# A change to a kernel

A Trainium2 kernel in Tile. Each change is traced through the code before it is run; then its result is given, and at the end why.

## The inputs

From the reference program:

~~~python
D_MODEL = 1024
BATCH = 1
SEQ = 2048
DEPTH = 1
PLE_DIM = 256
EPS = 1e-6
GM_WIDTH = 512
GM_GROUPS = 8
GM_CHUNK = 128
HG_HEADS = 4
HG_KEY = 128
HG_VAL = 128
HG_CHUNK = 64
HG_KW = HG_HEADS * HG_KEY
HG_VW = HG_HEADS * HG_VAL
IN_SPLITS = [GM_WIDTH, GM_WIDTH, HG_KW, HG_KW, HG_VW, HG_VW, D_MODEL, D_MODEL]
IN_COLS = sum(IN_SPLITS)
N_GROUPS = 4
EXP_PER_GROUP = 8
N_EXPERTS = N_GROUPS * EXP_PER_GROUP
TOP_K = 2
D_EXPERT = 512
MOE_BLOCK = 128
kernel_name = "hybrid_gmlp_hgrn2_hmoe_block"
_drawn_inputs = setup_inputs
def setup_inputs(seed: int = 0) -> dict:
    key = jax.random.key(seed)
    ks = jax.random.split(key, 24)
    def nrm(k, shape, scale):
        return jax.random.normal(k, shape, jnp.float32) * scale
    def gain(k, shape):
        return 1.0 + 0.05 * jax.random.normal(k, shape, jnp.float32)
    L = DEPTH
    return {
        "x": nrm(ks[0], (BATCH, SEQ, D_MODEL), 1.0),
        "p": nrm(ks[1], (DEPTH, BATCH, SEQ, PLE_DIM), 1.0),
        "g_mix": gain(ks[2], (L, D_MODEL)),
        "w_in": nrm(ks[3], (L, D_MODEL, IN_COLS), D_MODEL ** -0.5),
        "gm_ln_g": gain(ks[4], (L, GM_WIDTH)),
        "gm_ln_b": nrm(ks[5], (L, GM_WIDTH), 0.02),
        "gm_w_sp": nrm(ks[6], (L, GM_GROUPS, GM_CHUNK, GM_CHUNK), 0.1 * GM_CHUNK ** -0.5),
        "gm_b_sp": gain(ks[7], (L, GM_GROUPS, GM_CHUNK)),
        "w_up_a": nrm(ks[8], (L, GM_WIDTH, D_MODEL), GM_WIDTH ** -0.5),
        "hg_lb_param": gain(ks[9], (L + 1, HG_KW)),
        "hg_norm_g": gain(ks[10], (L, HG_VW)),
        "w_up_b": nrm(ks[11], (L, HG_VW, D_MODEL), HG_VW ** -0.5),
        "w_out": nrm(ks[12], (L, D_MODEL, D_MODEL), D_MODEL ** -0.5),
        "g_ffn": gain(ks[13], (L, D_MODEL)),
        "w_grp": nrm(ks[14], (L, D_MODEL, N_GROUPS), D_MODEL ** -0.5),
        "w_exp": nrm(ks[15], (L, D_MODEL, N_EXPERTS), D_MODEL ** -0.5),
        "w1": nrm(ks[16], (L, N_EXPERTS, D_MODEL, D_EXPERT), D_MODEL ** -0.5),
        "w3": nrm(ks[17], (L, N_EXPERTS, D_MODEL, D_EXPERT), D_MODEL ** -0.5),
        "w2": nrm(ks[18], (L, N_EXPERTS, D_EXPERT, D_MODEL), D_EXPERT ** -0.5),
        "g_ple": gain(ks[19], (L, D_MODEL)),
        "w_pg": nrm(ks[20], (L, D_MODEL, D_MODEL), D_MODEL ** -0.5),
        "w_ple": nrm(ks[21], (L, PLE_DIM, D_MODEL), PLE_DIM ** -0.5),
        "g_final": gain(ks[22], (D_MODEL,)),
    }
def setup_inputs(seed=0):
    import zlib
    import numpy as np
    out = dict(_drawn_inputs(seed))
    spreads = {}
    factors = {'gm_ln_g': 26.176, 'gm_ln_b': 42.9, 'hg_lb_param': 21.832, 'g_ple': 6.708}
    for name, (base, spread) in spreads.items():
        noise = np.random.default_rng([zlib.crc32(name.encode()), seed]).standard_normal(out[name].shape)
        drawn = base * np.exp(spread * noise) if base else spread * noise
        out[name] = __import__('jax').numpy.asarray(drawn.astype(out[name].dtype))
    for name, factor in factors.items():
        out[name] = (out[name] * factor).astype(out[name].dtype)
    return out
~~~

## The kernel

This version passes the check below. Parts that the changes do not touch are left out, as marked.

~~~python
from contextlib import ExitStack
import concourse.bass as bass
import concourse.tile as tile
from concourse import mybir
from concourse._compat import with_exitstack
from concourse.masks import make_identity
F32 = mybir.dt.float32
F32R = mybir.dt.float32r
BF16 = mybir.dt.bfloat16
I32 = mybir.dt.int32
U32 = mybir.dt.uint32
U8 = mybir.dt.uint8
AF = mybir.ActivationFunctionType
OP = mybir.AluOpType
AX = mybir.AxisListType
SYNC = mybir.DependencyInfo(mybir.DependencyClass.Sync, mybir.DependencyReason.DATA)
NOSYNC = mybir.DependencyInfo(mybir.DependencyClass.NoSync, mybir.DependencyReason.DATA)
PSUM = bass.MemoryType.PSUM
DRAM = bass.MemoryType.DRAM
T = 2048
D = 1024
KT = D // 128
NT = T // 128
TB = 512
NB = T // TB
MB = TB // 128
GW = 512
HW = 512
NH = 4
PLE = 256
NG = 4
EPG = 8
NE = 32
DE = 512
EPS = 1e-6
BIG = 1e30
# ... lines 37 to 48 stand in the diff
LASTP = 2
POOLK = 7,
CUTS = 0, 512, 768, 1024
XB = 6
PB = 5
SB = 3
STEPS = "load+30 product+00 add+20 r add+21 r turn+20 product+01 sigmoid-11 squares+20 squares+21 mult-11 r plus-11 r squares-10 squares-11 sigmoid+00 hi+20 hi+21 r r r lo+20 r lo+21 r r mult+00 r plus+00 r store-20"
LAST1 = "product+00 product+01 product+02 sigmoid-11 r r r r r r r r r r r r store-20 mult-11 plus-11 squares-10 squares-11 scale-10 store-10 sigmoid+00 mult+00 plus+00 sigmoid+01 mult+01 plus+01"
LAST2 = "squares-10 gain-10 some-11 part-10 sigmoid-12 mult-12 plus-12 some-12 root-10 ends-10"
PGE = 3
FIRST = "load+00 W3 load+10 load+20 w0 w1 P0 w2 P1 w3 P2 w4 P3 w5 P4 P5 sig P6 add+00 add+01 turn+00 hi+00 lo+00 hi+01 lo+01 P7 w6 w7 product+00 add+10 add+11 turn+10 squares+00 squares+01 squares+10 squares+11 add+20 add+21 both hi+10 lo+10 hi+11 lo+11 product+01 turn+20 sigmoid+00 hi+20 lo+20 hi+21 lo+21 mult+00 plus+00 squares+20 squares+21 load+30 gfin"
POOLG = 3
FILL = "HHHHFFFFFFFFF"
def bcast_rows(ap, n, parts=128):
    return bass.AP(tensor=ap.tensor, offset=ap.offset, ap=[[0, parts], [1, n]])
def token_rows(vec, tv, pgrp):
    vec.tensor_single_scalar(tv, tv, 1, op=OP.arith_shift_right)
    vec.tensor_scalar(tv, tv, 4.0, pgrp, op0=OP.mult, op1=OP.add)
@with_exitstack
def tile_hybrid_block(ctx: ExitStack, tc: tile.TileContext, a, out):
    nc = tc.nc
    vec, act, pool, pe = nc.vector, nc.scalar, nc.gpsimd, nc.tensor
# ... lines 71 to 74 left out
    const = ctx.enter_context(tc.tile_pool(name="const", bufs=1))
    dram = ctx.enter_context(tc.tile_pool(name="dram", bufs=1, space=DRAM))
    h2_d = dram.tile([T * 4, D // 4], F32, name="h2_d")
    tab_d = dram.tile([(T + 128) * NE, 1], I32, name="tab_d")
# ... lines 79 to 83 left out
    def mm():
        return ps_a.tile([128, 512], F32, name="pa")
    def px():
        return ps_b.tile([128, 512], F32, name="pb")
    ident = const.tile([128, 128], F32, name="ident")
# ... lines 89 to 91 left out
    gate = const.tile([128, NT, 2], F32, name="gate")
    counts = const.tile([1, NE], I32, name="counts")
    codes = const.tile([1, NG], I32, name="codes")
    gple = const.tile([128, KT], F32, name="gple")
    pgrp = const.tile([128, 1], F32, name="pgrp")
    plowf = const.tile([128, 1], F32, name="plowf")
    junk = const.tile([128, 512], BF16, name="junk")
    def after(ins, first):
        tc.add_manual_dep(ins.ins, first.ins.name, NOSYNC, reason="order on one engine")
    def in_order(done):
        prev = {}
        for ins in nc.cur_bb.bb.instructions[done:]:
            if ins.engine in prev:
                tc.add_manual_dep(ins, prev[ins.engine].name, NOSYNC, reason="order on one engine")
            prev[ins.engine] = ins
    def rsqrt(y, v, tmp, on_pool=False):
        vec.tensor_scalar(y.bitcast(I32), v.bitcast(I32), -0.5, 1597463007.0, op0=OP.mult, op1=OP.add)
        for _ in range(3):
# ... lines 110 to 118 left out
    def rms_scale(ss, n, pl, on_pool=False):
        rs = pl.tile([128, n], F32, name="rs")
# ... lines 121 to 126 left out
    with ExitStack() as fin, ExitStack() as route_ctx, ExitStack() as moe_ctx:
        mix_ctx = ExitStack()
        t2 = fin.enter_context(tc.tile_pool(name="t2", bufs=1))
        wple = t2.tile([128, 2, D], F32, name="wple")
        pT = t2.tile([128, 2, TB], F32, name="pT")
        pq = route_ctx.enter_context(tc.tile_pool(name="pq", bufs=1))
        mr = route_ctx.enter_context(tc.tile_pool(name="mr", bufs=1))
        rt = route_ctx.enter_context(tc.tile_pool(name="rt", bufs=1))
        sm = route_ctx.enter_context(tc.tile_pool(name="sm", bufs=2))
        wx = route_ctx.enter_context(tc.tile_pool(name="wx", bufs=8))
        r13 = [fin.enter_context(tc.tile_pool(name="r13a", bufs=4, side="right", reuse_waits="tile"))]
        gran = mix_ctx.enter_context(tc.tile_pool(name="gran", bufs=GB, side="right"))
        wraw = mix_ctx.enter_context(tc.tile_pool(name="wraw", bufs=RB, side="right"))
        mc = mix_ctx.enter_context(tc.tile_pool(name="mc", bufs=1, side="right"))
        wk = mix_ctx.enter_context(tc.tile_pool(name="wk", bufs=UB, side="right"))
        C = {}
# ... lines 143 to 148 left out
        def wgran(src, n2, n3):
            raw = wraw.tile([128, n2, n3], F32, name="wraw", tag="wraw")
# ... lines 151 to 161 left out
        def split(src):
            hi = u("hi", F32R)
            act.activation(hi, src, AF.Copy)
            lo = u("lo", F32R)
            vec.tensor_tensor(lo, src, hi.bitcast(F32), op=OP.subtract)
            return hi, lo
        def fm(w, c0, xs):
# ... lines 169 to 171 left out
            for kh in range(n_k // 4):
                hi, lo = wgran(wv[kh][:, :, c0:c0 + 128], 4, 128)
                for k4 in range(4):
                    k = 4 * kh + k4
                    xhi, xlo = xs[k]
# ... lines 177 to 180 left out
        def tm(w, c0, xs, between=None):
# ... lines 182 to 266 left out
            C["gffn"] = gffn = mr.tile([128, D], F32, name="gffn")
# ... lines 268 to 284 left out
            C["before"] = before = mr.tile([128, 128], BF16, name="before")
# ... lines 286 to 315 left out
                    xt = wx.tile([128, TB], F32, name="xt", tag="xt")
# ... lines 317 to 343 left out
            def __init__(self, b, h, it, h_t):
                self.b, self.h, self.it, self.h_t = b, h, it, h_t
                self.hs = slice(h * 128, (h + 1) * 128)
# ... lines 347 to 429 left out
        def gmlp(h_t, ya):
# ... lines 431 to 445 left out
            for m in range(MB):
                st = sm.tile([128, 6], F32, name="st")
# ... lines 448 to 456 left out
            for j in range(4):
                ps = px()
                for m in range(MB):
                    for g in range(2):
                        c0 = (2 * j + g) * 64
                        pe.matmul(ps[64 * g:64 * g + 64, m * 128:(m + 1) * 128], vt[m][:, c0:c0 + 64],
                                  C["wspT"][:, 2 * j + g], start=True, stop=True)
                t1 = u("t1")
# ... lines 465 to 481 left out
        def ple_turn(raw, to):
            for k in range(2):
                pp = px()
                for m in range(MB):
                    pe.transpose(pp[:, m * 128:(m + 1) * 128], raw[:, m, k * 128:(k + 1) * 128], ident)
                vec.tensor_copy(to[:, k], pp)
        def ple_tile(m, turned, o, cols=range(2)):
            for c in cols:
                cs = slice(512 * c, 512 * c + 512)
# ... lines 491 to 494 left out
        def load_x1(b):
            x1 = []
            for m in range(MB):
                r0 = b * TB + m * 128
                hs = []
                for c in range(2):
                    xr = wx.tile([128, TB], F32, name="x1l", tag="xt") if b + 1 == NB else u("x1")
# ... lines 502 to 517 left out
        def column(k, x1, new):
            pt = px()
# ... lines 520 to 527 left out
        def logits(pl, k, part):
# ... lines 529 to 532 left out
            if k:
                pe.matmul(pl[:100], C["wr"][:, k], hi, start=False, stop=k == KT - 1)
        def router(b, x1, ss, pl, k0, new, new_h):
            pl = pl or mm()
            part = None
            for k in range(k0, KT):
                last, part = part, column(k, x1, new)
                if last:
                    logits(pl, k - 1, last)
                if k == KT - 2:
                    rs = rms_scale(ss, MB, sm)
                if k < KT - 1:
                    yield
            logits(pl, KT - 1, part)
            lt = new("lt")
            act.activation(lt[:100], pl[:100], AF.Copy)
            yield
            pt = px().rearrange("p (m c) -> p m c", m=MB)
            for m in range(MB):
                pe.transpose(pt[:, m, 0:100], lt[:100, m * 128:(m + 1) * 128], ident[:100, :100])
            yield from route(b, pt, rs)
# ... lines 554 to 567 stand in the diff
                yield
        def route(b, pt, rs):
            L = rt.tile([128, MB, 36], F32, name="L")
            act.activation(L, pt[:, :, 0:36], AF.Copy)
            vec.tensor_tensor(L, L, pt[:, :, 64:100], op=OP.add)
            gl = L[:, :, 0:NG]
            gm = rt.tile([128, MB], F32, name="gm")
            vec.tensor_reduce(gm, gl, axis=AX.X, op=OP.max)
            gmb = gm[:, :, None].to_broadcast([128, MB, NG])
            gq = rt.tile([128, MB, NG], F32, name="gq")
            vec.tensor_tensor(gq, gl, gmb, op=OP.is_equal)
            vec.tensor_tensor(gq, gq, C["wt4"], op=OP.mult)
            gw = rt.tile([128, MB], F32, name="gw")
            vec.tensor_reduce(gw, gq, axis=AX.X, op=OP.max)
            for m in range(MB):
                vec.tensor_scalar(gq[:, m], C["wt4"][:, m], gw[:, m:m + 1], -BIG, op0=OP.not_equal, op1=OP.mult)
            ep = rt.tile([128, MB, NE], F32, name="ep")
            vec.tensor_tensor(ep.rearrange("p m (g e) -> p m g e", g=NG),
                              L[:, :, NG:].rearrange("p m (g e) -> p m g e", g=NG),
                              gq[:, :, :, None].to_broadcast([128, MB, NG, EPG]), op=OP.add)
# ... lines 588 to 614 left out
            for m in range(MB):
                for j in range(2):
                    sc = pool.indirect_dma_start(
                        out=tab_d, out_offset=bass.IndirectOffsetOnAxis(ap=ad[:, m, j:j + 1], axis=0),
                        in_=C["tokval"][:, b * MB + m, j:j + 1], in_offset=None)
                    for o in scat:
                        tc.declare_no_dep(sc.ins, o.ins, reason="different slots")
                    scat.append(sc)
# ... lines 623 to 625 left out
            vec.tensor_tensor(ge, gl, gmb, op=OP.subtract)
            vec.tensor_tensor(ge, ge, rs[:, :, None].to_broadcast([128, MB, NG]), op=OP.mult)
            act.activation(ge, ge, AF.Exp)
            pg = rt.tile([128, MB], F32, name="pg")
            vec.tensor_reduce(pg, ge, axis=AX.X, op=OP.add)
            vec.reciprocal(pg, pg)
            ed = rt.tile([128, MB], F32, name="ed")
            vec.tensor_tensor(ed, m8[:, :, 1], m8[:, :, 0], op=OP.subtract)
            vec.tensor_tensor(ed, ed, rs, op=OP.mult)
            act.activation(ed, ed, AF.Exp)
            er = rt.tile([128, MB], F32, name="er")
            vec.tensor_scalar(er, ed, 1.0, None, op0=OP.add)
            vec.reciprocal(er, er)
            gs = slice(b * MB, (b + 1) * MB)
            vec.tensor_tensor(gate[:, gs, 0], er, pg, op=OP.mult)
            vec.tensor_tensor(er, er, ed, op=OP.mult)
            vec.tensor_tensor(gate[:, gs, 1], er, pg, op=OP.mult)
# ... lines 643 to 670 stand in the diff
        gmix = mcols("gmix", a["g_mix"][0], KT)
        h_t = build_h(xs)
        pend = None
        for b in range(NB):
            if b == 0:
                setup_hgrn()
            it = [u("it") for _ in range(MB)]
            for cg in range(2):
                ps = tm(w_in, 2048 + 256 * cg, h_t)
                for m in range(MB):
                    act.activation(it[m][:, cg * 256:cg * 256 + 256], ps[m // 2][:, (m % 2) * 256:(m % 2) * 256 + 256],
                                   AF.Copy)
# ... lines 683 to 686 left out
            for step in HGRN.split():
                if step == "G":
# ... lines 689 to 691 left out
                elif step == "R":
                    next(ro, None)
                else:
                    getattr(hd[int(step[-1])], step[:-1])()
            for _ in ro:
# ... lines 697 to 702 left out
            if b + 1 < NB:
                xs = load_x(b + 1)
            else:
                pturn = {1: pT, 2: pq.tile([128, 2, TB], F32, name="pT2"), 3: pT}
                praw = pq.tile([128, MB, PLE], F32, name="praw")
# ... lines 708 to 713 left out
            x1 = load_x1(b)
# ... lines 715 to 722 left out
            parts = []
# ... lines 724 to 733 left out
        last = router(*pend, u, lambda: h_pair())
        for _ in range(EARLY):
            next(last)
        pt = px()
        pe.matmul(pt[:, 0:NE], C["onesb"], C["acc"], start=True, stop=True)
        vec.tensor_copy(counts, pt[0:1, 0:NE])
        code = sm.tile([1, 3, NG], F32, name="code")
        for j, top in enumerate((128.0, 160.0, 192.0)):
            bit = C["bits"][:, j]
# ... lines 743 to 747 left out
        xe = moe_ctx.enter_context(tc.tile_pool(name="xe", bufs=1, side="right", reuse_waits="tile"))
        rw = moe_ctx.enter_context(tc.tile_pool(name="rw", bufs=1, side="right", reuse_waits="tile"))
        rh_ctx = ExitStack()
        rh = rh_ctx.enter_context(tc.tile_pool(name="rh", bufs=4, side="right", reuse_waits="tile"))
        pgraw = []
        def load_pg(k2, behind=None):
            t = r13[0].tile([128, 2, D], F32, name="pgraw", tag="w13")
            ld = nc.sync.dma_start(t, a["w_pg"][0, 256 * k2:256 * k2 + 256].rearrange("(k p) c -> p k c", p=128))
            if behind:
                after(ld, behind)
            pgraw.extend((t[:, 0], t[:, 1]))
        puts = []
        def load_table():
            for P in range(4):
                nc.sync.dma_start(tokidx[32 * P:32 * P + 32].rearrange("i (q e) -> i q e", e=NE),
                                  tab_d[0:192 * NE].rearrange("(q i e) o -> i q (e o)", i=32, e=NE))
            vec.tensor_copy(traw, tokidx)
            token_rows(vec, tokidx, pgrp)
        def gather(g, idx, e=0, step=1):
            for q in range(g.shape[1]):
                at = e + q * step
                ins = pool.indirect_dma_start(out=g[:, q], out_offset=None, in_=h2_d,
                                              in_offset=bass.IndirectOffsetOnAxis(ap=idx[:, at:at + 1], axis=0),
                                              bounds_check=4 * T - 1, oob_is_err=False)
            return ins
        def put(y, idx):
            n = D // y.shape[1]
            st = pool.indirect_dma_start(out=y_d.rearrange("r (q c) -> (r q) c", q=n),
                                         out_offset=bass.IndirectOffsetOnAxis(ap=idx, axis=0),
                                         in_=y, in_offset=None, bounds_check=2 * T * n - 1, oob_is_err=False)
# ... lines 778 to 1059 stand in the diff
        fs = fin.enter_context(tc.tile_pool(name="fs", bufs=4, side="right", reuse_waits="tile"))
        gfin = fs.tile([128, D], F32, name="gfin", bufs=1)
        y_v = y_d.rearrange("(m p j) d -> m p j d", p=128, j=2)
        class Tile:
            def __init__(self, mt):
                self.mt = mt
                self.xt = fp.tile([128, D], F32, name="xt", bufs=XB)
                nc.sync.dma_start(self.xt, x1_d[mt])
                self.yt = fp.tile([128, 2, D], F32, name="yt", bufs=2)
                self.load = nc.sync.dma_start(self.yt, y_v[mt])
                if mt >= MB:
                    self.pt = fp.tile([128, D], F32, name="pt", bufs=PB)
                    nc.sync.dma_start(self.pt, ple_d[mt])
                self.ps, self.sg = [], {}
                ends = CUTS if mt + 1 == NT else (0, 512, D)
                self.cs = [slice(*e) for e in zip(ends, ends[1:])]
                self.ws = [e.stop - e.start for e in self.cs]
            def add(self, j):
                vec.scalar_tensor_tensor(self.xt, self.yt[:, j], gate[:, self.mt, j:j + 1], self.xt,
                                         op0=OP.mult, op1=OP.add)
            def squares(self, c):
                if c == 0:
                    self.ss = fs.tile([128, 4], F32, name="ss", bufs=6)
                act.activation(junk, self.xt[:, 512 * c:512 * c + 512], AF.Square, accum_out=self.ss[:, c:c + 1])
            def some(self, c):
                act.activation(junk[:, 0:self.ws[c]], self.xt[:, self.cs[c]], AF.Square, accum_out=self.ss[:, c:c + 1])
# ... lines 1086 to 1107 left out
            def hi(self, k2):
                act.activation(self.hhi[:, 4 * k2:4 * k2 + 4], self.pp[k2], AF.Copy)
            def lo(self, k2):
                ks = slice(4 * k2, 4 * k2 + 4)
                vec.tensor_tensor(self.hlo[:, ks], self.pp[k2], self.hhi[:, ks].bitcast(F32), op=OP.subtract)
            def product(self, c):
                cs = self.cs[c]
# ... lines 1115 to 1121 left out
            def sigmoid(self, c):
                self.sg[c] = fp.tile([128, 512], F32, name="sg", bufs=SB)[:, 0:self.ws[c]]
# ... lines 1124 to 1132 left out
            def ends(self, n):
                cs = slice(0, 512), slice(512, D)
# ... lines 1135 to 1160 left out
        ts, done, wpg, turn = {}, [], [], None
        def step(mt, word):
# ... lines 1163 to 1187 left out
                    done.append(fp.tile([128, D], F32, name="pt", bufs=PB))
# ... lines 1189 to 1225 left out
~~~

## The check

Each version is built for the chip and then run in the instruction-level simulator with its race detector on. The run must end, and the outputs must be finite and agree with the reference within bounds. A version can fail by a data race, a semaphore race, a deadlock, NaN or inf, wrong values, a read of memory that it has not written, or a refusal by the build. The simulator fills memory that was never written with NaN and refuses most reads of bytes that still belong to an earlier tile. Tile gives a tile its slot at its first write; tiles of one tag take their slots in the order in which the code first writes them, while other ready work may be reordered; a deadlock over slots is found when the kernel is built.

## Change 1, to the kernel above

~~~diff
--- before.py
+++ after.py
@@ -37,12 +37,10 @@
 GB = 7
 RB = 3
 UB = 30
-MHI = 3
-MLO = 3
+SPL = 5
+W2B = 8
 HGRN = "forget0 R query0 R decay0 og0 R og20 forget1 R att0 query1 state0 decay1 og1 read0 R og21 forget2 R R R norm0 att1 query2 decay2 og2 state1 forget3 read1 R norm1 att2 og22 og3 query3 R state2 decay3 R G og23 att3 G read2 G state3 norm2 G read3 norm3"
-ONE = "m1 s2 s3 s4 p0 p1 p2 s5 p3 s6 g0 p4 s7 p5 w0 a0 p6 p7 w1 g1 b0 a1 b1 t0 t1 x0 b2 b3 l0 e0 e1 y0"
-MORE = "m1 s2 s3 s4 p0 p1 p2 s5 p3 s6 q0 q1 g0 h0 p4 s7 p5 w0 p6 j0 a0 p7 w1 w2 q2 q3 g1 h1 b0 w3 b1 a1 t0 j1 c0 c1 t1 x0 b2 c2 b3 c3 l0 e0 e1 y0 z0"
-SLOW = "s0 p0 s1 p1 s2 p2 s3 p3 g0 s4 p4 s5 p5 s6 p6 s7 p7 g1 a0 w0 b0 w1 b1 a1 b2 b3 y0"
+PART = "h2 l2 P0 P1 h3 l3 T G P2 B0 X h4 l4 B1 h5 l5 x B2 h6 l6 y B3 h7 l7 P3 P4 Y v0 u0 P5 v1 u1 P6 H0 L0 P7 H1 L1 S"
 ORDER = [EPG * g + i for i in range(EPG) for g in (0, 1, 3, 2)]
 EARLY = 4
 E0 = 0, 0, 2, 2
@@ -554,14 +552,11 @@
             for m in range(MB):
                 mt = b * MB + m
                 hx = new_h()
-                for P in range(4):
-                    for c in range(2):
-                        pv = lambda t: t.rearrange("p (k P j) -> p P k j", P=4, j=32)[:, P]
-                        o = hx[P // 2][:, (P % 2) * 256 + c * 128:(P % 2) * 256 + c * 128 + 128]
-                        vec.scalar_tensor_tensor(o.rearrange("p (k j) -> p k j", j=32), pv(x1[m][c]),
-                                                 rs[:, m:m + 1], pv(C["gffn"][:, 512 * c:512 * c + 512]),
-                                                 op0=OP.mult, op1=OP.mult)
+                pkj = lambda t: t.rearrange("p (P k j) -> p P j k", P=2, k=KT)
+                pjk = lambda t: t.rearrange("p (P j k) -> p P j k", P=2, k=KT)
                 for c in range(2):
+                    vec.scalar_tensor_tensor(pkj(hx[c]), pjk(x1[m][c]), rs[:, m:m + 1],
+                                             pjk(C["gffn"][:, 512 * c:512 * c + 512]), op0=OP.mult, op1=OP.mult)
                     (nc.sync if b + 1 == NB else pool).dma_start(
                         h2_d[mt * 512:(mt + 1) * 512].rearrange("(t P) c -> t P c", P=4)[:, 2 * c:2 * c + 2],
                         hx[c].rearrange("p (P f) -> p P f", P=2))
@@ -643,28 +638,25 @@
             yield
         def u_pair():
             return [u("hx") for _ in range(2)]
-        def w13_src(e, n, k, nk, fh):
-            w = (a["w1"], a["w3"])[n][0, e]
-            return w.rearrange("(k p) c -> p k c", p=128)[:, k:k + nk, 256 * fh:256 * fh + 256]
         first = []
+        def behind_rows(ld):
+            for ins in first:
+                tc.add_manual_dep(ld.ins, ins.ins.name, SYNC, reason="the rows come first")
         def load_expert(i):
             e = ORDER[i]
-            w13, w2 = {}, {}
-            for fh in range(2):
-                for kh in range(2):
-                    t = r13[i % 2].tile([128, 4, 2, 256], F32, name="w13r", tag="w13")
-                    for n in range(2):
-                        ld = nc.sync.dma_start(t[:, :, n], w13_src(e, n, 4 * kh, 4, fh))
-                        for ins in first if i else ():
-                            tc.add_manual_dep(ld.ins, ins.ins.name, SYNC, reason="the rows come first")
-                    for h in range(2):
-                        w13[4 * fh + 2 * kh + h] = t[:, 2 * h:2 * h + 2]
-                    yield
+            w13, w2 = [], []
+            for t in range(4):
+                raw = r13[i % 2].tile([128, 2, 2, 512], F32, name="w13r", tag="w13")
+                for n in range(2):
+                    w = (a["w1"], a["w3"])[n][0, e].rearrange("(p k) c -> p k c", k=KT)
+                    ld = nc.sync.dma_start(raw[:, n], w[:, 2 * t:2 * t + 2])
+                    if i:
+                        behind_rows(ld)
+                w13.extend((raw[:, :, 0], raw[:, :, 1]))
+                yield
             for k in range(4):
-                w2[k] = rw.tile([128, 1, D], F32, name="w2r", tag="w2", bufs=7)
-                ld = nc.sync.dma_start(w2[k][:, 0], a["w2"][0, e, 128 * k:128 * k + 128])
-                for ins in first:
-                    tc.add_manual_dep(ld.ins, ins.ins.name, SYNC, reason="the rows come first")
+                w2.append(rw.tile([128, D], F32, name="w2r", tag="w2", bufs=W2B))
+                behind_rows(nc.sync.dma_start(w2[k], a["w2"][0, e, 128 * k:128 * k + 128]))
             yield w13, w2
         loading = load_expert(0)
         xs = load_x(0)
@@ -778,282 +770,227 @@
             for o in puts:
                 tc.declare_no_dep(st.ins, o.ins, reason="rows of other assignments")
             puts.append(st)
-        class Block:
-            def __init__(self, xs, w13, w2, idx, early=None, nxt=None):
-                self.xs, self.w13, self.w2, self.idx, self.nxt = xs, w13, w2, idx, nxt
-                self.early = early
-                if early:
-                    self.parts = {0: early[0][:2]}
+        def turn_rows(to, g):
+            vec.transpose(to.rearrange("p k (q i) -> p k q i", i=32), g.rearrange("p q (k j) -> p k q j", j=32))
+        class Expert:
+            def __init__(self, i):
+                self.e = ORDER[i]
+                self.parts = {}
+                self.py = []
+            def fetch(self):
+                self.rows = rows = xe.tile([128, 6, 256], F32, name="rows", tag="rows", bufs=2)
+                if self.e in ORDER[0:2]:
+                    pool.memset(rows, 0.0)
+                return gather(rows, tokidx, self.e, NE)
+            def X(self):
+                self.xr = xe.tile([128, KT, 192], F32, name="xr", tag="xr", bufs=2)
+                turn_rows(self.xr, self.rows)
+            def x(self):
+                self.xhi = xl.tile([128, KT, 128], F32R, name="xhi", tag="xhi", bufs=2)
+                act.activation(self.xhi, self.xr[:, :, 0:128], AF.Copy)
+            def y(self):
+                self.xlo = xl.tile([128, KT, 128], F32R, name="xlo", tag="xlo", bufs=2)
+                vec.tensor_tensor(self.xlo, self.xr[:, :, 0:128], self.xhi.bitcast(F32), op=OP.subtract)
+            def raw(self, k):
+                return self.w13[k] if k < KT else self.w2[k - KT].rearrange("p (n c) -> p n c", n=2)
+            def hi(self, k):
+                t = xe.tile([128, 2, 512], F32R, name="ehi", tag="ehi", bufs=SPL)
+                act.activation(t, self.raw(k), AF.Copy)
+                self.parts[k] = t, None
+            def lo(self, k):
+                hi = self.parts[k][0]
+                t = xe.tile([128, 2, 512], F32R, name="elo", tag="elo", bufs=SPL)
+                vec.tensor_tensor(t, self.raw(k), hi.bitcast(F32), op=OP.subtract)
+                self.parts[k] = hi, t
+            def P(self, k):
+                if k == 0:
+                    self.ph = [mm() for _ in range(2)]
+                hi, lo = self.parts.pop(k)
+                for w, xp in ((hi, self.xhi), (lo, self.xhi), (hi, self.xlo)):
+                    for n in range(2):
+                        pe.matmul(self.ph[n], xp[:, k], w[:, n], start=k == 0 and w is hi and xp is self.xhi,
+                                  stop=k == KT - 1 and xp is self.xlo)
+            def S(self):
+                self.g = xl.tile([128, 512], F32, name="g", tag="g", bufs=1)
+                act.activation(self.g, self.ph[0], AF.Silu)
+                vec.tensor_tensor(self.g, self.ph[1], self.g, op=OP.mult)
+            def T(self):
+                self.pt = px()
+                for j in range(4):
+                    pe.transpose(self.pt[:, 128 * j:128 * j + 128], self.g[:, 128 * j:128 * j + 128], ident)
+            def G(self):
+                self.ghi = xl.tile([128, 256], F32R, name="ghi", tag="ghi", bufs=1)
+                act.activation(self.ghi, self.pt[:, 0:256], AF.Copy)
+                self.glo = xl.tile([128, 256], F32R, name="glo", tag="glo", bufs=1)
+                vec.tensor_tensor(self.glo, self.pt[:, 0:256], self.ghi.bitcast(F32), op=OP.subtract)
+                self.gt = xl.tile([128, 256], F32, name="gt", tag="gt", bufs=1)
+                act.activation(self.gt, self.pt[:, 256:512], AF.Copy)
+            def B(self, k):
+                if k == 0:
+                    self.py = [px() for _ in range(2)]
+                js = slice(128 * (k % 2), 128 * (k % 2) + 128)
+                if k < 2:
+                    hi, lo = self.parts.pop(KT + k)
+                    pairs = [(self.ghi, hi), (self.ghi, lo), (self.glo, hi)]
                 else:
-                    self.parts = {}
-                self.ph, self.gate, self.gt, self.gs, self.py = {}, {}, {}, {}, []
-            def run(self, steps, chain=True):
-                done = len(nc.cur_bb.bb.instructions)
-                self.ws = {int(step[1:]) for step in steps.split() if step[0] == "w"}
-                for step in steps.split():
-                    getattr(self, step[0])(int(step[1:]))
-                if chain:
-                    in_order(done)
-            def s(self, i):
-                self.parts[i] = wsplit(self.w13(i), (2, 2, 256))
-            def w(self, k):
-                self.parts[8 + k] = wsplit(self.w2[k], (1, D))
-            def m(self, i):
-                hi, lo, raw = self.early[i]
-                lo = xe.tile([128, 2, 2, 256], F32R, name="elo", tag="elo", bufs=MLO)
-                vec.tensor_tensor(lo, raw, hi.bitcast(F32), op=OP.subtract)
-                self.parts[i] = hi, lo
-            def t(self, bb):
-                if self.nxt:
-                    g, raw = self.nxt[1][bb]
-                    vec.transpose(raw.rearrange("p k (q i) -> p k q i", i=32), g.rearrange("p q (k j) -> p k q j", j=32))
-            def x(self, bb):
-                if self.nxt:
-                    act.activation(self.nxt[0][0], self.nxt[1][0][1], AF.Copy)
-            def l(self, bb):
-                if self.nxt:
-                    xhi, xlo = self.nxt[0]
-                    vec.tensor_tensor(xlo, self.nxt[1][0][1], xhi.bitcast(F32), op=OP.subtract)
-            def e(self, i):
-                if self.nxt:
-                    hi, lo, raw = self.nxt[2][i]
-                    act.activation(hi, raw, AF.Copy)
-                    if lo is not None:
-                        vec.tensor_tensor(lo, raw, hi.bitcast(F32), op=OP.subtract)
-            def y(self, bb):
-                y = xe.tile([128, D], F32, name="y", tag="y", bufs=3)
-                act.activation(y[:, 0:512], self.py[2 * bb], AF.Copy)
-                vec.tensor_copy(y[:, 512:], self.py[2 * bb + 1])
-                put(y, self.idx[bb])
-            def out(self, bb, c, k, pairs):
-                if 2 * bb + c == len(self.py):
-                    self.py.append(px())
+                    pairs = [(self.gt, self.raw(KT + k))]
                 for i, (g, w) in enumerate(pairs):
-                    pe.matmul(self.py[2 * bb + c], g, w, start=k == 0 and i == 0, stop=k == 3 and i == len(pairs) - 1)
-        class OneBlock(Block):
-            def p(self, i):
-                fh, kp = divmod(i, 4)
-                if kp == 0:
-                    self.ph[fh] = mm()
-                hi, lo = self.parts.pop(i)
-                xhi, xlo = self.xs
-                for w, xp in ((hi, xhi), (hi, xlo), (lo, xhi)):
-                    for j in range(2):
-                        k = 2 * kp + j
-                        pe.matmul(self.ph[fh], xp[:, k], w[:, j].rearrange("p n c -> p (n c)"),
-                                  start=k == 0 and w is hi and xp is xhi, stop=k == KT - 1 and w is lo)
-            def g(self, fh):
-                ph = self.ph.pop(fh)
-                t = xl.tile([128, 256], F32, name="g", tag="g", bufs=3)
-                act.activation(t, ph[:, 0:256], AF.Silu)
-                vec.tensor_tensor(t, ph[:, 256:], t, op=OP.mult)
-                self.gate[fh] = t
-            def a(self, fh):
-                t = self.gate.pop(fh)
-                pt = mm()[:, 0:256]
-                for j in range(2):
-                    pe.transpose(pt[:, 128 * j:128 * j + 128], t[:, 128 * j:128 * j + 128], ident)
-                ks = {2 * fh, 2 * fh + 1}
-                if ks & self.ws:
-                    self.gs[fh] = gsplit(pt)
-                if ks - self.ws:
-                    self.gt[fh] = xl.tile([128, 256], F32, name="g", tag="g", bufs=3)
-                    act.activation(self.gt[fh], pt, AF.Copy)
-            def b(self, k):
-                js = slice(128 * (k % 2), 128 * (k % 2) + 128)
-                cs = [slice(512 * c, 512 * c + 512) for c in range(2)]
+                    for c in range(2):
+                        pe.matmul(self.py[c], g[:, js], w[:, c], start=k == 0 and i == 0, stop=k == 3)
+            def Y(self):
+                y = xe.tile([128, D], F32, name="y", tag="y", bufs=2)
                 for c in range(2):
-                    if k in self.ws:
-                        (gh, gl), (hi, lo) = self.gs[k // 2], self.parts[8 + k]
-                        pairs = [(gh[:, js], hi[:, 0, cs[c]]), (gh[:, js], lo[:, 0, cs[c]]), (gl[:, js], hi[:, 0, cs[c]])]
-                    else:
-                        pairs = [(self.gt[k // 2][:, js], self.w2[k][:, 0, cs[c]])]
-                    self.out(0, c, k, pairs)
-        class MoreThanOne(OneBlock):
-            def __init__(self, more, xmore, *args):
-                super().__init__(*args)
-                self.more, self.xmore, self.tiles = more, xmore, 128 // more
-                self.qh, self.sums, self.st = {}, {}, {}
-            def q(self, i):
-                fh, kq = divmod(i, 2)
-                if kq == 0:
-                    self.qh[fh] = mm()
-                for k in range(4 * kq, 4 * kq + 4):
-                    w = self.w13(4 * fh + k // 2)[:, k % 2].rearrange("p n c -> p (n c)")
-                    o = self.more * (k % self.tiles)
-                    pe.matmul(self.qh[fh][o:o + self.more], self.xmore[:, k, 0:self.more], w,
-                              start=k < self.tiles, stop=k + self.tiles >= KT, skip_group_check=True)
-            def h(self, fh):
-                self.sums[fh] = xl.tile([128, 512], F32, name="sums", tag="sums", bufs=1)
-                act.activation(self.sums[fh], self.qh.pop(fh), AF.Copy)
-            def j(self, fh):
-                t, m = self.sums.pop(fh), self.more
-                pt = mm()[:, 0:4 * m]
-                for c in range(4):
-                    pe.matmul(pt[:, m * c:m * c + m], t[:, 128 * c:128 * c + 128], pick[m], start=True, stop=True)
-                g = xl.tile([128, 128], F32, name="sg", tag="sg", bufs=2)[:, 0:2 * m]
-                act.activation(g, pt[:, 0:2 * m], AF.Silu)
-                vec.tensor_tensor(g, pt[:, 2 * m:], g, op=OP.mult)
-                self.st[fh] = g
-            def c(self, k):
-                m = self.more
-                js = slice(m * (k % 2), m * (k % 2) + m)
-                n = D // self.tiles
-                if k == 0:
-                    self.pz = px()[:, 0:n]
-                for q in range(self.tiles):
-                    pe.matmul(self.pz[m * q:m * q + m], self.st[k // 2][:, js], self.w2[k][:, 0, n * q:n * q + n],
-                              start=k == 0, stop=k == 3, skip_group_check=True)
-            def z(self, bb):
-                y = xe.tile([128, 512], F32, name="yz", tag="yz", bufs=2)[:, 0:D // self.tiles]
-                act.activation(y, self.pz, AF.Copy)
-                put(y, self.idx[1])
+                    act.activation(y[:, 512 * c:512 * c + 512], self.py[c], AF.Copy)
+                put(y, yi[:, self.e:self.e + 1])
+            def some(self, s):
+                pa, pt, pz = px(), px(), px()
+                for k in range(KT):
+                    for q in range(4):
+                        pe.matmul(pa[32 * q:32 * q + 32, 0:256], self.xr[:, k, 128 + 32 * s:160 + 32 * s],
+                                  self.w13[k][:, :, 128 * q:128 * q + 128], start=k == 0, stop=k == KT - 1,
+                                  skip_group_check=True)
+                t = xl.tile([128, 128], F32, name="sg", tag="sg", bufs=2)
+                act.activation(t, pa[:, 0:128], AF.Silu)
+                vec.tensor_tensor(t, pa[:, 128:256], t, op=OP.mult)
+                pe.transpose(pt[:, 0:128], t, ident)
+                st = xl.tile([128, 128], F32, name="st", tag="sg", bufs=2)
+                vec.tensor_copy(st, pt[:, 0:128])
+                for k in range(4):
+                    for q in range(4):
+                        pe.matmul(pz[32 * q:32 * q + 32, 0:256], st[:, 32 * k:32 * k + 32],
+                                  self.w2[k][:, 256 * q:256 * q + 256], start=k == 0, stop=k == 3,
+                                  skip_group_check=True)
+                yz = xl.tile([128, 256], F32, name="yz", tag="yz", bufs=2)
+                act.activation(yz, pz[:, 0:256], AF.Copy)
+                put(yz, ym[s][:, self.e:self.e + 1])
+            def rest(self):
+                e = self.e
+                n = nc.values_load(counts[0:1, e:e + 1], min_val=0, max_val=T)
+                with tc.For_i(192, n, 128) as r:
+                    tv = xe.tile([128, 4], I32, name="tvd", tag="tvd", bufs=1)
+                    for q in range(4):
+                        pool.dma_start(
+                            tv[32 * q:32 * q + 32],
+                            tab_d[bass.ds(r * NE, 128 * NE)].rearrange("(q i e) o -> i e (q o)", q=4, i=32)[:, e])
+                    yv = xe.tile([128, 1], I32, name="yvd", tag="yvd", bufs=1)
+                    for q in range(4):
+                        vec.tensor_copy(yv[32 * q:32 * q + 32], tv[32 * q:32 * q + 32, q:q + 1])
+                    token_rows(vec, tv, pgrp)
+                    gx = xe.tile([128, 4, 256], F32, name="gx", tag="y", bufs=2)
+                    vec.memset(gx, 0.0)
+                    gather(gx, tv)
+                    xt = xe.tile([128, KT, 128], F32, name="xt", tag="y", bufs=2)
+                    turn_rows(xt, gx)
+                    ph = [mm() for _ in range(2)]
+                    for k in range(KT):
+                        for n in range(2):
+                            pe.matmul(ph[n], xt[:, k], self.w13[k][:, n], start=k == 0, stop=k == KT - 1)
+                    t = xl.tile([128, 512], F32, name="rg", tag="rg", bufs=1)
+                    act.activation(t, ph[0], AF.Silu)
+                    vec.tensor_tensor(t, ph[1], t, op=OP.mult)
+                    pt = px()
+                    for j in range(4):
+                        pe.transpose(pt[:, 128 * j:128 * j + 128], t[:, 128 * j:128 * j + 128], ident)
+                    vec.tensor_copy(t, pt)
+                    py = [mm() for _ in range(2)]
+                    for k in range(4):
+                        for c in range(2):
+                            pe.matmul(py[c], t[:, 128 * k:128 * k + 128], self.w2[k][:, 512 * c:512 * c + 512],
+                                      start=k == 0, stop=k == 3)
+                    yr = xe.tile([128, D], F32, name="yr", tag="y", bufs=2)
+                    for c in range(2):
+                        act.activation(yr[:, 512 * c:512 * c + 512], py[c], AF.Copy)
+                    put(yr, yv)
         def ple():
-            n = 0
             for m4 in range(1, NB):
                 if m4 == 3:
                     ple_turn(praw, pturn[3])
                 for m in range(MB):
-                    if n < len(free):
-                        o = free[n].rearrange("p q c -> p (q c)")
-                    else:
-                        o = xe.tile([128, D], F32, name="po", tag="y", bufs=3)
-                    n += 1
+                    o = xe.tile([128, D], F32, name="po", tag="rows", bufs=2)
                     ple_tile(m, pturn[m4], o)
                     nc.sync.dma_start(ple_d[m4 * MB + m], o)
                     yield
-        def wsplit_tiles(shape):
-            return (xe.tile([128, *shape], F32R, name="ehi", tag="ehi", bufs=MHI),
-                    xe.tile([128, *shape], F32R, name="elo", tag="elo", bufs=MLO))
-        def wsplit(raw, shape):
-            hi, lo = wsplit_tiles(shape)
-            act.activation(hi, raw, AF.Copy)
-            vec.tensor_tensor(lo, raw, hi.bitcast(F32), op=OP.subtract)
-            return hi, lo
-        def gsplit(g):
-            ghi = xl.tile([128, 256], F32R, name="ghi", tag="ghi", bufs=2)
-            act.activation(ghi, g, AF.Copy)
-            glo = xl.tile([128, 256], F32R, name="glo", tag="glo", bufs=2)
-            vec.tensor_tensor(glo, g, ghi.bitcast(F32), op=OP.subtract)
-            return ghi, glo
-        def new_xs():
-            return tuple(xl.tile([128, KT, 128], F32R, name=n, tag=n, bufs=2) for n in ("xhi", "xlo"))
-        def fetch(i):
-            e = ORDER[i]
-            rows[i] = [f.pop(0) for f in (free, free2)]
-            g = gather(rows[i][0], tokidx, e, NE)
-            gather(rows[i][1], tokidx, 4 * NE + e, NE)
-            return g
-        def as_x(t):
-            return t.rearrange("p q c -> p (q c)").rearrange("p (k i) -> p k i", i=128)
-        def arrival(i):
-            g0, g1 = rows[i]
-            to = free.pop()
-            free.extend((to, g0))
-            free2.append(g1)
-            early = [(phi[:, 2 * j:2 * j + 2], None if j else plo, nxt[0][j]) for j in range(2)]
-            xmore = xl.tile([128, KT, 64], F32, name="xmore", tag="xmore", bufs=2)
-            return new_xs(), [(g0, as_x(to)), (g1, xmore)], early
         def h_pair():
             t = rh.tile([128, 2, 512], F32, name="hxp", tag="rh")
             return [t[:, 0], t[:, 1]]
-        def h_new(name, dt=F32):
-            return rh.tile([128, 512], dt, name=name, tag="rh")
-        free = [xe.tile([128, 4, 256], F32, name=f"gb{j}") for j in range(3)]
-        free2 = [xe.tile([128, 2, 256], F32, name=f"gs{j}") for j in range(2)]
-        pick = {m: xe.tile([128, m], F32, name=f"pick{m}") for m in (32, 64)}
-        vec.tensor_tensor(pick[64], ident[:, 0:64], ident[:, 64:128], op=OP.add)
-        vec.tensor_tensor(pick[32], pick[64][:, 0:32], pick[64][:, 32:64], op=OP.add)
-        rows = {}
-        phi = xe.tile([128, 4, 2, 256], F32R, name="phi")
-        plo = xe.tile([128, 2, 2, 256], F32R, name="plo")
         fill = ple()
-        for g in free2:
-            pool.memset(g, 0.0)
         yi = xe.tile([128, NE], I32, name="yi")
-        ym = {m: xe.tile([128, NE], I32, name=f"ym{m}") for m in (32, 64)}
+        ym = [xe.tile([128, NE], I32, name=f"ym{j}") for j in range(2)]
         traw, tokidx = (xe.tile([128, 6 * NE], I32, name=n) for n in ("traw", "tokidx"))
         for step in FILL:
             next({"F": fill, "H": last, "E": loading}[step])
+        for _ in fill:
+            pass
         load_table()
-        first.append(fetch(0))
-        fetch(1)
-        nxt = list(loading)[-1]
+        ex = [Expert(i) for i in range(NE)]
+        first.append(ex[0].fetch())
+        ex[1].fetch()
+        ex[0].w13, ex[0].w2 = list(loading)[-1]
         te = traw.rearrange("p (q e) -> p q e", e=NE)
-        vec.tensor_scalar(ym[32], te[:, 4], 4.0, pgrp, op0=OP.mult, op1=OP.add)
+        for j in range(2):
+            vec.tensor_scalar(ym[j], te[:, 4 + j], 4.0, pgrp, op0=OP.mult, op1=OP.add)
         for q in range(4):
             ps = slice(32 * q, 32 * q + 32)
             vec.tensor_copy(yi[ps], te[ps, q])
-            vec.tensor_scalar(ym[64][ps], te[ps, 4 + q % 2], 2.0, float(q // 2), op0=OP.mult, op1=OP.add)
-        for _ in fill:
-            pass
         route_ctx.close()
         rh_ctx.close()
         r13.append(moe_ctx.enter_context(tc.tile_pool(name="r13b", bufs=4, side="right", reuse_waits="tile")))
         xl = moe_ctx.enter_context(tc.tile_pool(name="xl", bufs=1, reuse_waits="tile"))
-        coming = arrival(0)
-        Block(None, None, None, None, nxt=coming).run("t0 t1 x0 l0 e0 e1")
-        first.clear()
         codes_r, loads = [], []
         def load(src, top):
             done = len(nc.cur_bb.bb.instructions)
             n = nc.values_load(src, min_val=0, max_val=top)
             loads.extend(nc.cur_bb.bb.instructions[done:])
             return n
-        for i, e in enumerate(ORDER):
-            w13, w2 = nxt
-            behind = fetch(i + 2) if i + 2 < NE else None
+        done = len(nc.cur_bb.bb.instructions)
+        for k in range(2):
+            ex[0].hi(k)
+            ex[0].lo(k)
+        ex[0].X()
+        ex[0].x()
+        ex[0].y()
+        in_order(done)
+        for i in range(NE + 1):
+            was, now, then = (ex[j] if 0 <= j < NE else None for j in (i - 1, i, i + 1))
             if i == 0:
                 for g in range(NG):
                     codes_r.append(load(codes[0:1, g:g + 1], 8 ** EPG - 1))
-                last = {}
-                for ins in loads:
-                    if ins.engine in last:
-                        tc.add_manual_dep(ins, last[ins.engine].name, NOSYNC, reason="order on one engine")
-                    elif ins.engine == behind.ins.engine:
-                        tc.add_manual_dep(ins, behind.ins.name, NOSYNC, reason="order on one engine")
-                    last[ins.engine] = ins
-            now, coming = coming, None
-            xs = now[0]
-            if i + 1 < NE:
-                nxt = list(load_expert(i + 1))[-1]
-                coming = arrival(i + 1)
-            else:
+            done = len(nc.cur_bb.bb.instructions)
+            if then:
+                then.w13, then.w2 = list(load_expert(i + 1))[-1]
+                if i == 0:
+                    first.clear()
+            elif now:
                 nc.sync.dma_start(gple, a["g_ple"][0].rearrange("(n p) -> p n", p=128))
                 for k2 in range(PGE):
                     load_pg(k2)
-            if i + 1 == NE:
-                praw = free[0].rearrange("p a c -> p (a c)").rearrange("p (m c) -> p m c", m=MB)
+                praw = xe.tile([128, MB, PLE], F32, name="praw0", tag="rows", bufs=2)
                 ple_rows(0, praw)
-            args = xs, w13.get, w2
-            idx = yi[:, e:e + 1]
-            with tc.If((codes_r[e // EPG] & 8 ** (e % EPG)) != 0) as more:
-                with tc.If((codes_r[e // EPG] & 2 * 8 ** (e % EPG)) != 0) as most:
-                    with tc.If((codes_r[e // EPG] & 4 * 8 ** (e % EPG)) != 0) as beyond:
-                        OneBlock(*args, [idx], now[2], coming).run(ONE)
-                        n = nc.values_load(counts[0:1, e:e + 1], min_val=0, max_val=T)
-                        with tc.For_i(128, n, 128) as r:
-                            tv = xe.tile([128, 4], I32, name="tvd", tag="tvd", bufs=1)
-                            for q in range(4):
-                                pool.dma_start(
-                                    tv[32 * q:32 * q + 32],
-                                    tab_d[bass.ds(r * NE, 128 * NE)].rearrange("(q i e) o -> i e (q o)", q=4, i=32)[:, e])
-                            yv = xe.tile([128, 1], I32, name="yvd", tag="yvd", bufs=1)
-                            for q in range(4):
-                                vec.tensor_copy(yv[32 * q:32 * q + 32], tv[32 * q:32 * q + 32, q:q + 1])
-                            token_rows(vec, tv, pgrp)
-                            gx, xr = (xe.tile([128, 4, 256], F32, name=n, tag="y", bufs=3) for n in ("gx", "xr"))
-                            vec.memset(gx, 0.0)
-                            gather(gx, tv)
-                            Block(None, None, None, None, nxt=(xs, [(gx, as_x(xr))], None)).run("t0 x0 l0", False)
-                            OneBlock(*args, [yv]).run(SLOW, False)
-                    with beyond.Else():
-                        MoreThanOne(64, now[1][1][1], *args, [idx, ym[64][:, e:e + 1]], now[2], coming).run(MORE)
-                with most.Else():
-                    MoreThanOne(32, now[1][1][1], *args, [idx, ym[32][:, e:e + 1]], now[2], coming).run(MORE)
-            with more.Else():
-                OneBlock(*args, [idx], now[2], coming).run(ONE)
-        ple_turn(praw, pT)
+            if i + 2 < NE:
+                ex[i + 2].fetch()
+            if now is None:
+                ple_turn(praw, pT)
+            for word in PART.split():
+                name, k = word[0], int(word[1:] or 0)
+                if name in "TGBY":
+                    if was:
+                        getattr(was, name)(*([k] if name == "B" else []))
+                elif name in "HLXxy":
+                    if then:
+                        getattr(then, {"H": "hi", "L": "lo"}.get(name, name))(*([k] if name in "HL" else []))
+                elif now:
+                    if name in "vu":
+                        k += KT
+                    getattr(now, {"h": "hi", "l": "lo", "v": "hi", "u": "lo"}.get(name, name))(*([k] if name != "S" else []))
+            in_order(done)
+            if now:
+                code, bit = codes_r[now.e // EPG], 8 ** (now.e % EPG)
+                with tc.If((code & bit) != 0):
+                    now.some(0)
+                    with tc.If((code & 2 * bit) != 0):
+                        now.some(1)
+                        with tc.If((code & 4 * bit) != 0):
+                            now.rest()
         moe_ctx.close()
         wg_p = fin.enter_context(tc.tile_pool(name="wg_p", bufs=1, side="right", reuse_waits="tile"))
         fp = fin.enter_context(tc.tile_pool(name="fp", bufs=3, side="right", reuse_waits="tile"))
~~~

### Trace

1. The hunks in order.
- Constants: `MHI`, `MLO`, `ONE`, `MORE`, `SLOW` go; `SPL = 5`, `W2B = 8` and `PART` come.
- Router: `hx` is written in a different column order, then stored to `h2_d` as before.
- `load_expert`: w13 rows are taken as `(p k)`, tag `w13` [128,2,2,512]; `w2` is [128,D] with bufs 8.
- Block classes: replaced by `Expert`, with tags `rows`, `xr`, `xhi`, `xlo`, `ehi`, `elo`, `g`, `ghi`, `glo`, `gt`, `y`, `sg`, `yz`, `rg`, `tvd`, `yvd`; PSUM comes from `mm()` and `px()`.
- `ple`: `po` moves to tag `rows`.
- Setup: `gb`, `gs`, `pick`, `phi`, `plo` go; `ym` becomes a list.
- Main loop: NE+1 trips over `PART`, then nested Ifs per expert.

2. Router layout. Are contraction indices still paired? Within half c, a 512-column source is read as P=2, j=32, k=8, so the source column is 256P+8j+k, and it is stored at 256P+32k+j. `turn_rows` transposes each 32x32 block: q,(k j) becomes partition 32q'+j for gather partition block q', with each P gathered on its own partition quarter. Global column 256P+8j+k therefore lands on partition 32P+j at k, that is column 8p+k. The weights use `"(p k) c -> p k c"`, also row 8p+k. The layouts agree.

3. Weight loads. w13 tile t holds k = 2t, 2t+1 with n outermost; `raw[:, :, 0]` is [128,2(n),512], and `P` reads `w[:, n]`. Four tiles per expert fill the 4 slots of `r13[i % 2]`. Expert i+1 takes the slots of i-1, whose last readers are `P7` and its Ifs, issued in trip i-1. No cycle follows. `w2` bufs 8 holds two experts. Expert i+1 takes the slots of i-1, whose `B3` runs in trip i without needing expert i+1's weights. That closes.

4. Split slots, 5 each of `ehi` and `elo`. Trip i starts with parts 0,1 held; h2 makes 3; P0,P1 release two; h3,h4,h5 make 4 (2..5), less P2 which precedes h4, so 3. h6 and h7 come with P2 gone: 3..7 is 5 live. v0 comes after P3,P4: 5,6,7,v0 is 4. v1 after P5: 6,7,v0,v1. H0 after P6: 7,v0,v1,H0 is 4. H1 after P7 is 4. The next trip's h2 is the fifth, and B0 precedes h4. At h3, P0 and P1 precede it: v0,v1,2,3 is 4. Before h4, P2 and B0 have run: v1,3,4. h5 follows B1. No slot wait forms a cycle.

5. PSUM. `P(0)` takes two `mm` and `S` reads them. T takes a `px` that `G` reads before `B0` takes two, which `Y` releases. `some` takes three. `rest` takes two `mm`, one `px`, two `mm`. The bank counts of `ps_a` and `ps_b` are left out.

6. `some`: four products write partitions 32q of `pa` in separate quadrants. `start` clears a bank by quadrant, as the Trainium skill says on its PSUM page, so they do not clear one another. The moving slice `[:, :, 128q:128q+128]` is 256 columns and fits. After the transpose, `st[:, 32k+...]` holds token columns of quadrant k, and `w2[k]` covers rows 128k. They match.

7. Rows. `fetch` allocates a fresh `rows` tile per expert, but only `if self.e in ORDER[0:2]` is it memset. `gather` has `bounds_check=4 * T - 1, oob_is_err=False`, so an index past the table writes nothing. There are 4096 assignments over 32 experts, 128 on average, against 192 places, so some places are empty. If their indices are out of range (the table's initial contents are left out), `turn_rows(self.xr, self.rows)` for expert 2 reads bytes that still hold what expert 0's tile held. The removed code used persistent `gb`/`gs` tiles, for which those bytes stayed the same tile's. This is a strong suspicion of a refused read, in the simulator only.

8. Space in the expert phase, bytes per partition, new code. `xe`:
- `ehi` 5*4096 = 20480 and `elo` 20480.
- `rows` 2*6144 = 12288 and `xr` 2*8*192*4 = 12288.
- `y` 2*4096 = 8192.
- `yi` 128, `ym` 256, `traw`+`tokidx` 1536, `tvd`+`yvd` 20.
- Sum 75668.

`rw` is 8*4096 = 32768. `r13a` and `r13b` are 32768 each, 65536 together. `xl`: `xhi` 8192, `xlo` 8192, `g` 2048, `ghi`/`glo`/`gt` 3072, `sg` 1024, `yz` 2048, `rg` 2048, sum 26624. The four total 200596.

9. Still open in that phase: `t2` with `wple` 8192 and `pT` 4096, 12288 together, since it sits in `fin`. The printed `const` tiles: `ident` 512, `gate` 128, `counts` 128, `codes` 16, `gple` 32, `pgrp` and `plowf` 8, `junk` 1024, sum 1848. Total 200596+12288+1848 = 214732, before any left-out constant and any padding.

10. The limit. The Trainium skill's SBUF page gives 224 KiB less 16 KiB of descriptor scratch, about 208 KiB = 212992. The new total is over by 1740.

11. Is the accounting sound? The old version in the same way:
- `xe`: splits 24576, `y` 12288, `yz` 4096, `gb` 12288, `gs` 4096, `pick` 384, `phi` 8192, `plo` 4096, indices 1920, `tvd`+`yvd` 20, sum 71956.
- `rw` 28672 and `r13` 65536.
- `xl`: `g` 3072, `sums` 2048, `sg` 1024, `ghi`+`glo` 4096, `xhi`+`xlo` 16384, `xmore` 4096, sum 30720.
- With 12288+1848 the sum is 211020.

That fits under about 212,800 with about 1,800 left, as a passing version must. The change adds 3712, more than the room. No pool in the new sum closes before `xl` and `r13b` are filled: `moe_ctx.close()` comes after the loop, and `route_ctx` and `rh_ctx`, which close earlier, are not counted.

12. Fill phase. `po` uses `rows` twice over, and `for _ in fill: pass` runs before `ex[0].fetch()`, so the slots rotate cleanly. `praw0` takes a `rows` slot in trip 31, after the reads by `X` in trip 30. Both close.

13. Weighing. Layout, slots and split order close. Two faults remain, the second only a suspicion: an SBUF sum 1740 bytes over the stated room, met when pools are placed at build, and the `rows` places that the gather skips, met only in the run. The build comes first. The margin is small and the limit is given as approximate, so the second fault stays the alternative. The forecast is a refusal for lack of SBUF space.

Verdict before the run: the build refuses it (chance of passing: 13 in 100).

### Result

The version was refused by the build.

~~~text
AssertionError: scalar_tensor_tensor: out lowers to [[512, 128], [256, 2], [1, 32], [32, 8]], which has 3 free dimensions of more than one element; the compiler back end takes at most two besides the partition dimension (contiguous dimensions merge: slice or rearrange the operand so that they do, or issue one scalar_tensor_tensor per outer index) (the compiler back end: "ScalarTensorTensor instruction requires 2D or 3D inputs")
  line 1160, in kernel: tile_hybrid_block(tc, aps, o)
  line 685, in tile_hybrid_block: next(ro, None)
  line 558, in router: vec.scalar_tensor_tensor(pkj(hx[c]), pjk(x1[m][c]), rs[:, m:m + 1],
~~~

## Trying a fix

The message refuses the `out` operand of the router's `scalar_tensor_tensor`. `pkj(hx[c])` views 512 columns as `p P j k`. After the partition entry `[512, 128]` its free entries are `[256, 2]` for P, `[1, 32]` for j and `[32, 8]` for k. No neighbours merge: P's step 256 is not 8 times 32, and j's step 1 is not 32 times 8. That leaves three free dimensions where two are allowed. The change set this off by folding the old loop over P into the view. Both inputs through `pjk` are contiguous, so only the output is at fault. A repair can issue one instruction per P, and has to keep the column order that `turn_rows` and the `(p k) c` weights need. The other printed `scalar_tensor_tensor`, in `Tile.add`, has operands of one contiguous free dimension.

~~~diff
--- before.py
+++ after.py
@@ -556,6 +556,8 @@
                 pjk = lambda t: t.rearrange("p (P j k) -> p P j k", P=2, k=KT)
                 for c in range(2):
-                    vec.scalar_tensor_tensor(pkj(hx[c]), pjk(x1[m][c]), rs[:, m:m + 1],
-                                             pjk(C["gffn"][:, 512 * c:512 * c + 512]), op0=OP.mult, op1=OP.mult)
+                    for P in range(2):
+                        vec.scalar_tensor_tensor(pkj(hx[c])[:, P], pjk(x1[m][c])[:, P], rs[:, m:m + 1],
+                                                 pjk(C["gffn"][:, 512 * c:512 * c + 512])[:, P],
+                                                 op0=OP.mult, op1=OP.mult)
                     (nc.sync if b + 1 == NB else pool).dma_start(
                         h2_d[mt * 512:(mt + 1) * 512].rearrange("(t P) c -> t P c", P=4)[:, 2 * c:2 * c + 2],
~~~

With P indexed away, the output keeps `[1, 32]` and `[32, 8]`, two free dimensions, and each input keeps one contiguous run of 256. The two instructions fill all 512 columns before the store, with unchanged values and no new tile. The build now reaches code that the first fault hid: the expert phase's space total, counted 1740 bytes over an approximate limit, and `rows` places that an out-of-range gather skips. Either may stop it, so a failure is likelier. Chance of passing: 30 in 100.

The patched version was refused by the build.

~~~text
ValueError: Not enough space for pool "xl" with 26 kb per partition, max_allocated=0 in MemoryType.SB. There was 24 kb per partition left
  Pool allocated at kernel.py:940
  line 1162, in kernel: tile_hybrid_block(tc, aps, o)
~~~

### A second try, on top of the first

The router refusal is gone, so the first cause held; the space fault of steps 8 to 12 now shows. The message says `xl` needs 26 kb per partition and 24 kb was left. Step 8's 26624 bytes for `xl` are exactly 26 kb; the change's larger `ehi`, `elo` and `w2r` rings leave too little. The rounding of 24 is unstated, so a repair should bring `xl` well below it. `rg` cannot share `g`'s slot, because `g` lives until the next trip's `T`. It can use tag `y` of `xe`: `gx`, `xt`, `rg`, `yr` never need three slots at once. That saves 2048 bytes, and one `yz` slot saves 1024: 23552 bytes, or 23 kb. Step 7's unwritten places are mended too, by clearing each new `rows` tile.

~~~diff
--- before.py
+++ after.py
@@ -782,6 +782,5 @@
             def fetch(self):
                 self.rows = rows = xe.tile([128, 6, 256], F32, name="rows", tag="rows", bufs=2)
-                if self.e in ORDER[0:2]:
-                    pool.memset(rows, 0.0)
+                pool.memset(rows, 0.0)
                 return gather(rows, tokidx, self.e, NE)
             def X(self):
@@ -863,5 +862,5 @@
                                   self.w2[k][:, 256 * q:256 * q + 256], start=k == 0, stop=k == 3,
                                   skip_group_check=True)
-                yz = xl.tile([128, 256], F32, name="yz", tag="yz", bufs=2)
+                yz = xl.tile([128, 256], F32, name="yz", tag="yz", bufs=1)
                 act.activation(yz, pz[:, 0:256], AF.Copy)
                 put(yz, ym[s][:, self.e:self.e + 1])
@@ -888,5 +887,5 @@
                         for n in range(2):
                             pe.matmul(ph[n], xt[:, k], self.w13[k][:, n], start=k == 0, stop=k == KT - 1)
-                    t = xl.tile([128, 512], F32, name="rg", tag="rg", bufs=1)
+                    t = xe.tile([128, 512], F32, name="rg", tag="y", bufs=2)
                     act.activation(t, ph[0], AF.Silu)
                     vec.tensor_tensor(t, ph[1], t, op=OP.mult)
~~~

`xl` at 23 kb is below the 24 kb left, whichever way that was rounded, and `xe` does not grow. `rg` reuses the slot of `gx` after `turn_rows`, and `yr` that of `xt` after its products, so no cycle forms. One `yz` slot only waits for the earlier `put`. Each `rows` tile now holds zeros wherever the gather skips. The left-out PSUM counts, where `some` needs three `px` tiles, and code not yet reached remain the risks. Chance of passing: 62 in 100.

The patched version passed the check.

The build and the simulated run now pass; the patched version was not run on a chip. The patch cures both refusals and keeps the change. It gives up the second `yz` slot. Clearing every `rows` tile puts a memset before every expert's gather, on a guess at left-out table contents. So "are mended too" is unproven. The space count stands in steps 8 to 11, not "steps 8 to 12"; step 12 is about slots. The first try's "P's step 256 is not 8 times 32" is false, since 8 times 32 is 256. P's neighbour is j, and P would merge with it only at a step of 32 times 1, which is 32; that the three entries do not merge still holds.

## Why change 1 failed

A `scalar_tensor_tensor` operand may keep at most two free dimensions after merging, a rule that comes from the build's message. The old loop over four P wrote one contiguous run each time.

Pools that are open together must fit in one partition, of which the Trainium skill's SBUF page gives about 208 KiB as usable. Before the change the smaller split and `w2` rings left room for the old, larger `xl`.

On a chip. The build refuses this version, so no program exists and nothing reaches a chip.

The trace in hindsight. The outcome was reached by a wrong cause for this run. Step 2 decided it: the step listed "P=2, j=32, k=8" and checked only the layout, not how many free dimensions the output keeps.

Step 13, "Two faults remain", misses the operand shape, which is met first, while the router is traced. Step 3, "whose last readers are `P7` and its Ifs", is false: `P` reads only the split tiles in `self.parts`, so the last readers of the raw w13 tiles are `h7`, `l7` and the Ifs; its conclusion that no cycle follows still stands. Step 12, "uses `rows` twice over", is false: 12 `po` tiles pass through two slots, six each. Step 4, "h2 makes 3", holds only in trip 0; later `v0` and `v1` are also held, making 5, which the step itself counts for the next trip.

Steps 8 to 11 recount correctly, with left-out constants and padding unknown, and the second run bore out the overflow: 1740 bytes short of 26624 leaves 24884, which agrees with the 24 kb reported. The patched version saves 3072, giving 211660, about 1,200 under about 212,800. Step 7 rested on left-out table contents, and no printed run shows the refused read that step 13 counts as a fault.

To carry over. When an operand of a `scalar_tensor_tensor` is a rearranged or sliced view, write out each operand's steps and counts, merge the contiguous ones, and check that at most two free dimensions remain. Take a counted space overflow seriously even where another refusal is met first.
